# A change to a kernel

A Trainium2 kernel in Tile. Each change is traced through the code before it is run; then its result is given, and at the end why.

## The inputs

From the reference program:

~~~python
D_MODEL = 1024
BATCH = 1
SEQ = 256
DEPTH = 1
GRID_W = 64
CTX_LEN = 256
N_MIXERS = 3
MIX_SHORTCONV = 0
MIX_HYENA = 1
MIX_ATTN = 2
CONV_W = 3
EPS = 1e-6
HY_ORDER = 2
HY_EMB = 33
HY_BANDS = (HY_EMB - 1) // 2
HY_FILTER_HIDDEN = 64
HY_FAST_DECAY = 0.3
HY_SLOW_DECAY = 1.5
HY_TARGET = 1e-2
HEAD_DIM = 128
N_Q_HEADS = D_MODEL // HEAD_DIM
N_KV_HEADS = 2
Q_PER_KV = N_Q_HEADS // N_KV_HEADS
AXIS_DIM = HEAD_DIM // 2
ROPE_THETA = 10000.0
Q_BLOCK = 128
N_EXPERTS = 16
EC_CAPACITY_FACTOR = 2
D_EXPERT = D_MODEL
POOL_WIDTH = D_MODEL // 2
POOL_WINDOWS = (2, 4, 8, 16)
POOL_GROUPS = len(POOL_WINDOWS)
POOL_GROUP_DIM = POOL_WIDTH // POOL_GROUPS
HEAD_DIM_2 = 64
ATTN_WIDTH = D_MODEL - POOL_WIDTH
ATTN_HEADS = ATTN_WIDTH // HEAD_DIM_2
MIX_WIDTH = POOL_WIDTH + ATTN_WIDTH
MOBA_BLOCK = 256
MOBA_TOPK = 3
Q_CHUNK = 128
MEM_LEN = 256
XATTN_HEADS = 4
XATTN_HEAD_DIM = D_MODEL // XATTN_HEADS
D_FF = 2816
CONV_WIDTH = 3
_drawn_inputs = setup_inputs
def setup_inputs(seed=0):
    out = dict(first_inputs(seed))
    for name, value in second_inputs(seed + 1).items():
        if name != "x":
            out[name + "_2"] = value
    return out
def setup_inputs(seed=0):
    import zlib
    import numpy as np
    out = dict(_drawn_inputs(seed))
    spreads = {}
    factors = {'ada_b': 3.322,
     'norm_g': 3.599,
     'q_norm_g_2': 5.714,
     'k_norm_g_2': 5.043,
     'norm_xattn_g_2': 5.977,
     'norm_mem_g_2': 4.188,
     'xq_norm_g_2': 5.873,
     'xk_norm_g_2': 6.696,
     'conv_b_2': 64.0,
     'pool_scale_2': 8.0,
     'norm_ffn_g_2': 8.0}
    for name, (base, spread) in spreads.items():
        noise = np.random.default_rng([zlib.crc32(name.encode()), seed]).standard_normal(out[name].shape)
        drawn = base * np.exp(spread * noise) if base else spread * noise
        out[name] = jnp.asarray(drawn.astype(out[name].dtype))
    for name, factor in factors.items():
        out[name] = (out[name] * factor).astype(out[name].dtype)
    return out
~~~

## The kernel

This version passes the check below. Parts that the changes do not touch are left out, as marked.

~~~python
from contextlib import ExitStack
import concourse.bass as bass
import concourse.tile as tile
from concourse import mybir
from concourse._compat import with_exitstack
from concourse.bass import ds, ts
F32 = mybir.dt.float32
F32R = mybir.dt.float32r
BF16 = mybir.dt.bfloat16
AF = mybir.ActivationFunctionType
ALU = mybir.AluOpType
AX = mybir.AxisListType
PSUM = bass.MemoryType.PSUM
P = 128
S = 256
D = 1024
KT = D // P
NE = 16
CAP = 32
DFF = 2816
NF = DFF // P
EPS = 1e-6
POOL_WINDOWS = (2, 4, 8, 16)
VECS = [
# ... lines 25 to 38 left out
VOFF = {}
# ... lines 40 to 43 left out
NVEC = _n
COFF = {"ident": 0, "iota": 128, "cos": 160, "sin": 288, "inv": 416, "mask": 480}
NCONST = 608
class Pipe:
    def __init__(self, lag):
        self.lag = lag
        self.q = []
        self.due = []
    def add(self, prep, pe, post=None):
        got = prep() if prep else None
        self.q.append([pe, post, got])
        if len(self.q) > 1:
            self._ready(self.q[-2])
        while len(self.q) > self.lag:
            self._pop()
    def _ready(self, e):
        if e[2] is not None and e[2][-1] is not None:
            e[2][-1]()
            e[2] = (*e[2][:-1], None)
    def job(self, fn, *a):
        self.add(None, lambda: fn(*a))
    def later(self, n, fn, *a):
        self.due.append([n, fn, a])
    def _pop(self):
        self._ready(self.q[0])
        pe, post, got = self.q.pop(0)
        if got is None:
            pe()
        else:
            pe(*got[:-1])
        due, self.due = self.due, []
        for d in due:
            d[0] -= 1
        self.due = [d for d in due if d[0] > 0]
        if post:
            post()
        for d in due:
            if d[0] <= 0:
                d[1](*d[2])
    def flush(self):
        while self.q:
            self._pop()
        while self.due:
            due, self.due = self.due, []
            for d in due:
                d[1](*d[2])
@with_exitstack
def dit_blocks_kernel(
# ... lines 92 to 113 left out
    outT: bass.AP,
    dbg=None,
):
    nc = tc.nc
    mm = nc.tensor.matmul
    ctx.enter_context(tc.manual_schedule())
    cp = ctx.enter_context(tc.tile_pool(name="cp", bufs=1))
    wr = ctx.enter_context(tc.tile_pool(name="wr", bufs=5))
    sp = ctx.enter_context(tc.tile_pool(name="sp", bufs=3))
    pacc = ctx.enter_context(tc.tile_pool(name="pacc", bufs=4, space=PSUM))
    pb = ctx.enter_context(tc.tile_pool(name="pb", bufs=4, space=PSUM))
    sm = ctx.enter_context(tc.tile_pool(name="sm", bufs=2))
    pipe = Pipe(3)
    vec = cp.tile([P, NVEC], F32, name="vec")
    nc.scalar.dma_start(vec, vecs)
    resid = cp.tile([P, KT, S], F32, name="resid")
    nc.sync.dma_start(resid, xT)
    con = cp.tile([P, 480], F32, name="con")
    nc.scalar.dma_start(con, consts[:, 0:480])
    poolw = cp.tile([P, 4, P], F32, name="poolw")
    qkg = cp.tile([P, 4, 64], F32, name="qkg")
    def V(name, i=0, n=1):
        o = VOFF[name] + i
        return vec[:, o : o + n]
    def C(name, n, i=0):
        o = COFF[name] + i
        return con[:, o : o + n]
    gg = cp.tile([P, 2], F32, name="gg")
    nc.gpsimd.tensor_mul(gg, V("xq_norm_g_2", 0, 2), V("xk_norm_g_2", 0, 2))
    ident = C("ident", P)
    ones = cp.tile([P, 1], F32, name="ones")
    nc.gpsimd.memset(ones, 1.0)
    half = cp.tile([P, 16], F32, name="half")
    nc.gpsimd.memset(half, -0.5)
    identb = cp.tile([P, P], BF16, name="identb")
    nc.gpsimd.tensor_copy(identb, ident)
    maskb = cp.tile([P, P], BF16, name="maskb")
    def actA(n):
        return cp.tile([P, 2, KT, S], F32R, tag="actA", name=n)
    def actB(n):
        return cp.tile([P, 2, KT, S], F32R, tag="actB", name=n)
    def f(ap):
        return ap.bitcast(F32)
    uid = [0]
    def nm(s):
        uid[0] += 1
        return f"{s}_{uid[0]}"
    extra = []
    nload = [0]
    def load(src, pieces=1, cols=False):
        nload[0] += 1
        pool = extra[0] if extra and nload[0] % 6 == 0 else wr
        t = pool.tile([P, 4096], F32, tag=f"w_{pool.name}", name=nm("w"))
        t = t.rearrange("p (a b) -> p a b", b=src.shape[2])[:, 0 : src.shape[1]]
        n = src.shape[2 if cols else 1] // pieces
        for i in range(pieces):
            sl = (slice(None), slice(None), ts(i, n)) if cols else (slice(None), ts(i, n))
            nc.sync.dma_start(t[sl], src[sl])
        return t
    def load_cols(w, c0, pieces=1, cols=False):
        return load(w[:, c0 : c0 + 512].rearrange("(k p) n -> p k n", p=P), pieces, cols)
    def load_rows(w, r0, n=512, pieces=1):
        return load(w[r0 : r0 + n, :].rearrange("(k p) n -> p k n", p=P), pieces)
    def split_w(wap):
        a, b = wap.shape[1], wap.shape[2]
        hi = sp.tile([P, a, b], F32R, tag="whi", name=nm("whi"), bufs=4)
        lo = sp.tile([P, a, b], F32R, tag="wlo", name=nm("wlo"))
        nc.scalar.copy(hi, wap)
        return hi, lo, lambda: nc.vector.tensor_sub(lo, wap, f(hi))
    def bank(pool, n="b"):
        return pool.tile([P, 512], F32, tag=pool.name, name=nm(n))
    def products(ps, hi, lo, act, ks, k0, first, last, **kw):
        for part in (ks[:-1], ks[-1:]):
            for k in part:
                mm(ps, hi[:, k], act[:, 0, k0 + k], start=(first and k == ks[0]), stop=False, **kw)
                mm(ps, hi[:, k], act[:, 1, k0 + k], start=False, stop=False, **kw)
            for k in part:
                mm(ps, lo[:, k], act[:, 0, k0 + k], start=False, stop=(last and k == ks[-1]), **kw)
    def proj_chan(w, act, post, pool=None):
        pool = pool or pb
        box = []
        def pe(hi, lo):
            box.append(bank(pool)[:, 0:S])
            products(box[0], hi, lo, act, range(KT), 0, True, True)
        pipe.add(lambda: split_w(w), pe, lambda: post(box[0]))
    def proj_part(w, act, banks, ms, k0, post=None):
        n = w.shape[1]
        out = lambda m: banks[m % 4][:, ts(m // 4, S)]
        def pe(hi, lo):
            for i, m in enumerate(ms):
                products(
                    out(m), hi[:, :, ts(i, P)], lo[:, :, ts(i, P)], act, range(n), k0, k0 == 0 and m < 4, k0 + n == KT, skip_group_check=True
                )
        def fin():
            for m in ms:
                post(m, out(m))
        pipe.add(lambda: split_w(w), pe, fin if post else None)
    def proj_tok(w, act, post, pool=None):
        pool = pool or pb
        pss = []
        def piece(k2):
            def pe(hi, lo):
                if k2 == 0:
                    pss.extend(bank(pool) for _ in range(2))
                for i in range(2):
                    k = 2 * k2 + i
                    for t in range(2):
                        mm(pss[t], act[:, 0, k, ts(t, P)], hi[:, i], start=(k == 0), stop=False)
                        mm(pss[t], act[:, 1, k, ts(t, P)], hi[:, i], start=False, stop=False)
                for i in range(2):
                    k = 2 * k2 + i
                    for t in range(2):
                        mm(pss[t], act[:, 0, k, ts(t, P)], lo[:, i], start=False, stop=(k == KT - 1))
            def fin():
                if k2 == KT // 2 - 1:
                    for t in range(2):
                        post(t, pss[t])
            pipe.add(lambda: split_w(w[:, 2 * k2 : 2 * k2 + 2]), pe, fin)
        return [lambda k2=k2: piece(k2) for k2 in range(KT // 2)]
    def square(src):
        sq = sm.tile([P, S], F32, tag="sq", name=nm("sq"))
        nc.scalar.activation(sq, src, AF.Square)
        return sq
    def add_square(total, src, first):
        if first:
            nc.scalar.activation(total, src, AF.Square)
        else:
            nc.gpsimd.tensor_add(total, total, square(src))
    def sum_sq(ssp, sq, first=True, last=True):
        for t in range(2):
            mm(ssp[:, t : t + 1], sq[:, ts(t, P)], ones, start=(first and t == 0), stop=last, skip_group_check=True)
    def rstd_of(ss, scale, n):
        a = sm.tile([P, n], F32, tag=f"rs_a{n}", name=nm("rsa"))
        nc.vector.tensor_scalar(a, ss, scale, EPS, ALU.mult, ALU.add)
        r = sm.tile([P, n], F32, tag=f"rs_r{n}", name=nm("rsr"))
        nc.gpsimd.tensor_tensor(r, a, half[:, 0:n], ALU.pow)
        return r
    def bcast_cols(ps, r):
        for t in range(2):
            mm(ps[:, ts(t, P)], r[:, t : t + 1].to_broadcast([P, P]), ident, start=True, stop=True)
    def rstd_bcast(r):
        ps = bank(pb)
        bcast_cols(ps[:, 0:S], r)
        rb = sm.tile([P, S], F32, tag="rb", name=nm("rb"), bufs=1)
        nc.vector.tensor_copy(rb, ps[:, 0:S])
        return rb
    def split_act(act, k, src):
        nc.scalar.copy(act[:, 0, k], src)
        nc.vector.tensor_sub(act[:, 1, k], src, f(act[:, 0, k]))
    def split_scaled(act, k, src, col):
        nc.scalar.activation(act[:, 0, k], src, AF.Copy, scale=col)
        def low():
            nc.vector.scalar_tensor_tensor(act[:, 1, k], src, col, f(act[:, 0, k]), ALU.mult, ALU.subtract)
        return low
    mcol = cp.tile([P, 48], F32, name="mcol")
    siluc = cp.tile([P, 8], F32, name="siluc")
# ... lines 270 to 272 left out
    mo = moe.enter_context(tc.tile_pool(name="mo", bufs=1))
    with (
        tc.tile_pool(name="pa", bufs=1) as pa,
        tc.tile_pool(name="pa2", bufs=2) as pa2,
        tc.tile_pool(name="wx", bufs=1) as wx,
    ):
        extra.append(wx)
        def ada_load(g, q, pieces=1):
            return load(ada_w[256 * q : 256 * q + 256, 2048 * g : 2048 * g + 2048].rearrange("(k p) n -> p k n", p=P), pieces)
        ada_ps = {}
        rows = {}
        def ada_piece(g, q, w):
# ... lines 285 to 296 left out
            if q == 3:
                rows[g] = pa2.tile([P, 512], F32, tag="rows", name=nm("rows"), bufs=1)
                nc.vector.tensor_copy(rows[g], ada_ps[g])
        def ada_turn(g):
            tp = bank(pacc, "adat")
            for b in range(4):
                nc.tensor.transpose(tp[:, ts(b, P)], rows[g][:, ts(b, P)], ident)
            nc.vector.tensor_add(
                mcol[:, 16 * g : 16 * g + 16].rearrange("p (j b) -> p j b", b=4),
                tp.rearrange("p (b j r) -> p j b r", b=4, j=4)[:, :, :, 0],
                V("ada_b", 16 * g, 16).rearrange("p (j b) -> p j b", b=4),
            )
        w_ada = [ada_load(0, q, 1 + q // 3) for q in range(4)]
        w_c0 = load_cols(sc_w_in, 1024, pieces=4, cols=True)
        mask = pa.tile([P, P], F32, name="mask")
        rtr = pa.tile([P, KT, NE], F32, name="rtr")
        xn = f(actB("xn")[:, 0])
        tot = pa2.tile([P, S], F32, tag="tot", name="tot0")
        for k in range(KT):
            add_square(tot, resid[:, k], k == 0)
        ada_piece(0, 0, w_ada[0])
        ssp = bank(pb, "ss")
        sum_sq(ssp, tot)
        ada_piece(0, 1, w_ada[1])
# ... lines 321 to 326 left out
        gm = pa.tile([P, 8], F32, name="gm1")
        nc.vector.scalar_tensor_tensor(gm, mcol[:, SC1 : SC1 + 8], 1.0, V("norm_g", 0, 8), ALU.add, ALU.mult)
        h = actA("h")
        def norm1():
            tt = {}
            for k in range(KT + 2):
                if k < KT:
                    nc.scalar.activation(h[:, 0, k], xn[:, k], AF.Identity, scale=gm[:, k : k + 1], bias=mcol[:, SH1 + k : SH1 + k + 1])
                    tt[k] = pa2.tile([P, S], F32, tag="ht", name=nm("ht"), bufs=3)
                    nc.gpsimd.tensor_scalar(tt[k], xn[:, k], gm[:, k : k + 1], mcol[:, SH1 + k : SH1 + k + 1], ALU.mult, ALU.add)
                if k >= 2:
                    nc.vector.tensor_sub(h[:, 1, k - 2], tt[k - 2], f(h[:, 0, k - 2]))
# ... lines 339 to 341 left out
        def post_c(m, ps):
            cs[m] = pa2.tile([P, S], F32, tag="c", name=nm("c"), bufs=4)
            nc.scalar.copy(cs[m], ps)
        pads = [pa.tile([P, S + 2], F32, name=f"pad{i}") for i in range(2)]
# ... lines 346 to 348 left out
        def post_v(m, ps):
            p = pads[m % 2]
            nc.vector.tensor_mul(p[:, 1 : S + 1], cs[m], ps)
            y = pa2.tile([P, S], F32, tag="y", name=nm("y"), bufs=4)
            nc.vector.tensor_scalar_mul(y, p[:, 0:S], V("sc_conv", m))
            for j in range(1, 3):
                nc.vector.scalar_tensor_tensor(y, p[:, j : j + S], V("sc_conv", 8 * j + m), y, ALU.mult, ALU.add)
            ys[m] = y
        def post_b(m, ps):
            if not z:
                z.append(actB("z"))
            zt = pa2.tile([P, S], F32, tag="zt", name=nm("zt"))
            nc.vector.tensor_mul(zt, ys[m], ps)
            split_act(z[0], m, zt)
        gm2 = pa.tile([P, 8], F32, name="gm2")
        rg = pa.tile([P, KT, NE], F32, name="rg")
        lbias = pa.tile([P, NE], F32, name="lbias")
        tot = pa2.tile([P, S], F32, tag="tot", name="tot1")
        psums = {}
        def post_lat(m, ps):
            nc.vector.scalar_tensor_tensor(resid[:, m], ps, mcol[:, G1 + m : G1 + m + 1], resid[:, m], ALU.mult, ALU.add)
            if m < KT - 1:
                add_square(tot, resid[:, m], m == 0)
            else:
                psums["sq"] = square(resid[:, m])
        def lat_logits(m):
            if m == 0:
                psums["lg"] = bank(pacc, "lg")
            for t in range(2):
                mm(
                    psums["lg"][:, ts(t, NE)],
                    resid[:, m, ts(t, P)],
                    rg[:, m],
                    start=(m == 0 and t == 0),
                    stop=(m == KT - 1),
                    skip_group_check=True,
                )
        def router_gain():
            nc.vector.scalar_tensor_tensor(gm2, mcol[:, SC2 : SC2 + 8], 1.0, V("norm_g", 8, 8), ALU.add, ALU.mult)
            nc.vector.tensor_mul(rg, rtr, gm2.rearrange("p (k e) -> p k e", e=1).to_broadcast([P, KT, NE]))
            lb = bank(pacc, "lb")
            for k in range(KT):
                mm(lb[:, 0:NE], mcol[:, SH2 + k : SH2 + k + 1].to_broadcast([P, P]), rtr[:, k], start=(k == 0), stop=(k == KT - 1))
            nc.vector.tensor_copy(lbias, lb[:, 0:NE])
            nc.gpsimd.tensor_copy(maskb, mask)
        def lat_end():
            psums["ss"] = bank(pacc, "ss")
            sum_sq(psums["ss"], tot, True, False)
            sum_sq(psums["ss"], psums["sq"], False, True)
        n = 0
        for hf in range(2):
            for c0, post in ((1024, post_c), (2048, post_v), (0, post_b)):
                w = load_cols(sc_w_in, c0 + 512 * hf) if n else w_c0
                wa = ada_load((n - 1) // 4 + 1, (n - 1) % 4) if n else None
                for i in range(4):
                    m = 4 * hf + i
                    proj_chan(w[:, :, ts(i, P)], h, lambda ps, m=m, post=post: post(m, ps))
                    if n == 0 and i == 0:
                        norm1()
                        nc.scalar.dma_start(mask, consts[:, 480:608])
                        nc.scalar.dma_start(rtr, router.rearrange("(k p) e -> p k e", p=P))
                    if wa is not None and i == 2:
                        pipe.job(ada_piece, (n - 1) // 4 + 1, (n - 1) % 4, wa)
                        if n == 5:
                            pipe.job(ada_turn, 1)
                n += 1
        w_so = [load_cols(sc_w_out, 0)]
        wa = [ada_load(2, 1), ada_load(2, 2)]
        w_so.append(load_cols(sc_w_out, 512))
        wa.append(ada_load(2, 3))
        for m in range(KT):
            proj_chan(w_so[m // 4][:, :, ts(m % 4, P)], z[0], lambda ps, m=m: post_lat(m, ps))
            if m in (0, 2, 4):
                pipe.job(ada_piece, 2, 1 + m // 2, wa[m // 2])
            if m == 5:
                pipe.add(None, lambda: ada_turn(2), router_gain)
            if m == 6:
                for i in range(4):
                    pipe.job(lat_logits, i)
        for i in range(4, KT):
            pipe.job(lat_logits, i)
        pipe.job(lat_end)
        pipe.flush()
        extra.clear()
        if dbg: dbg("lat1", resid)
        rc = rstd_of(psums["ss"][:, 0:2], 1.0 / D, 2)
        logit = pa.tile([P, 2, NE], F32, name="logit")
        for t in range(2):
            nc.vector.scalar_tensor_tensor(logit[:, t], psums["lg"][:, ts(t, NE)], rc[:, t : t + 1], lbias, ALU.mult, ALU.add)
        rbp = bank(pb)
        bcast_cols(rbp[:, 0:S], rc)
        mx = pa.tile([P, 2], F32, name="mx")
        nc.vector.reduce_max(mx, logit, axis=AX.X)
        nmx = pa.tile([P, 2], F32, name="nmx")
        nc.vector.tensor_scalar_mul(nmx, mx, -1.0)
        rb = sm.tile([P, S], F32, tag="rb", name=nm("rb"), bufs=1)
        nc.vector.tensor_copy(rb, rbp[:, 0:S])
        ex = pa.tile([P, 2, NE], F32, name="ex")
        sums = pa.tile([P, 2], F32, name="sums")
        for t in range(2):
            nc.scalar.activation(ex[:, t], logit[:, t], AF.Exp, bias=nmx[:, t : t + 1], accum_out=sums[:, t : t + 1])
        rsum = pa.tile([P, 2], F32, name="rsum")
        nc.vector.reciprocal(rsum, sums)
        aff = mo.tile([P, 2, NE], F32, name="aff")
        for t in range(2):
            nc.vector.tensor_scalar_mul(aff[:, t], ex[:, t], rsum[:, t : t + 1])
        at_ps = bank(pb, "at")
        for t in range(2):
            nc.tensor.transpose(at_ps[0:NE, ts(t, P)], aff[:, t], ident)
        cur = pa2.tile([NE, S], F32, tag="cur", name="cur0")
# ... lines 459 to 461 left out
        for k in range(KT):
            t = pa2.tile([P, S], F32, tag="ht", name=nm("ht"), bufs=3)
            nc.gpsimd.tensor_mul(t, resid[:, k], rb)
            nc.scalar.activation(h2[:, k], t, AF.Identity, scale=gm2[:, k : k + 1], bias=mcol[:, SH2 + k : SH2 + k + 1])
        for q in range(2):
            for t in range(2):
                tp = bank(pb, "tp")
                for i in range(4):
                    nc.tensor.transpose(tp[:, ts(i, P)], h2[:, 4 * q + i, ts(t, P)], ident)
                nc.scalar.copy(h2t[:, t, ts(q, 512)], tp)
        for r in range(CAP // 8):
            m8 = pa.tile([NE, 8], F32, name=f"m8_{r}")
            nc.vector.max(m8, cur)
            nxt = pa2.tile([NE, S], F32, tag="cur", name=f"cur{r + 1}")
            nc.vector.match_replace(nxt, m8, cur, -1.0)
            cur = nxt
        sel = pa.tile([NE, S], F32, name="sel")
        nc.vector.tensor_scalar(sel, cur, 0.0, None, ALU.is_lt)
        cs_ = pa.tile([NE, S], F32, name="cs_")
        nc.vector.tensor_tensor_scan(cs_, sel, sel, 0.0, ALU.add, ALU.bypass)
        nc.vector.tensor_mul(cs_, cs_, sel)
        sl_ps = bank(pacc, "sl")
        for t in range(2):
            nc.tensor.transpose(sl_ps[:, ts(t, NE)], cs_[:, ts(t, P)], ident[0:NE, 0:NE])
        slot = pa.tile([P, 2, NE], F32, name="slot")
        nc.vector.tensor_copy(slot.rearrange("p t e -> p (t e)"), sl_ps[:, 0 : 2 * NE])
        if dbg: dbg("slot", slot); dbg("aff", aff)
        onehot = [mo.tile([P, 2, 4, CAP], F32, name=f"onehot{i}") for i in range(4)]
# ... lines 490 to 497 left out
    mx = moe.enter_context(tc.tile_pool(name="mx", bufs=1))
    xs = [mx.tile([P, KT, 4 * CAP], F32, name=f"xs{i}") for i in range(4)]
    def gather(q):
        for k4 in range(2):
            ps = bank(pb, "gx")
            for i in range(4):
                for t in range(2):
# ... lines 505 to 516 left out
    def mem_norm():
        w = load(memT)
        ssm = bank(pb, "ssm")
        for k in range(KT):
            sum_sq(ssm, square(w[:, k]), k == 0, k == KT - 1)
        mrb = rstd_bcast(rstd_of(ssm[:, 0:2], 1.0 / D, 2))
        m_act.append(actB("m_act"))
        for k in range(KT):
            nc.vector.scalar_tensor_tensor(w[:, k], w[:, k], V("norm_mem_g_2", k), mrb, ALU.mult, ALU.mult)
            split_act(m_act[0], k, w[:, k])
    def mem_keys(q):
        if q == 0:
            kvt[0] = cp.tile([P, 2, KT, S], F32, tag="actA", name="kvt")
        xkT = kvt[0][:, 0]
        w = load_cols(w_xkv, 512 * q)
        def post_xk(m, ps):
            nc.vector.tensor_scalar_mul(xkT[:, m], ps, gg[:, m % 2 : m % 2 + 1])
            sqk[m] = square(ps)
        def norm(head):
            ssk = bank(pb, "ssk")
            for i in range(2):
                sum_sq(ssk, sqk[2 * head + i], i == 0, i == 1)
            r = rstd_of(ssk[:, 0:2], 1.0 / 256, 2)
            bp = bank(pb, "bk")[:, 0:S]
            bcast_cols(bp, r)
            for i in range(2):
                nc.vector.tensor_mul(xkT[:, 2 * head + i], xkT[:, 2 * head + i], bp)
# ... lines 544 to 550 left out
    def mem_values(q):
        xv = kvt[0][:, 1].rearrange("p k s -> p (k s)").rearrange("p (t d) -> p t d", t=2)
        w = load_cols(w_xkv, 1024 + 512 * q)
        for j in proj_tok(w, m_act[0], lambda t, ps: nc.scalar.copy(xv[:, t, ts(q, 512)], ps)):
            j()
        pipe.flush()
    def gathers():
        for q in range(1, 4):
            gather(q)
# ... lines 560 to 565 left out
    with tc.tile_pool(name="pe", bufs=2) as pe:
        acc = [bank(pacc, "acc") for _ in range(4)]
        for e in range(NE):
            q4, e4 = e // 4, e % 4
            stp = bank(pb, "stp")
            rep = pe.tile([P, 2, P], F32, tag="rep", name=nm("rep"))
# ... lines 572 to 593 left out
            st = pe.tile([P, S], F32R, tag="st", name=nm("st"))
            nc.vector.tensor_copy(st, stp[:, 0:S])
            gcol = pe.tile([P, 1], F32, tag="gcol", name=nm("gcol"))
            nc.vector.tensor_copy(gcol, stp[:, S : S + 1])
            sil = pe.tile([P, 256], F32, tag="sil", name=nm("sil"))
            nc.scalar.activation(sil, gu[:, 0], AF.Silu)
            hid = pe.tile([P, 256], F32, tag="hid", name=nm("hid"))
# ... lines 601 to 604 left out
            hT = pe.tile([P, 256], F32, tag="hT", name=nm("hT"))
            nc.vector.tensor_copy(hT, tp[:, 0:256])
            yp = bank(pb, "yp")
            for hf in range(2):
                wt = load_rows(w_downe[e], 512 * hf, pieces=4 if e == NE - 1 and hf else 1)
                for i in range(4):
                    k = 4 * hf + i
                    for j in range(4):
                        mm(
                            yp[32 * j : 32 * j + 32, 0:256],
                            hT[:, (k % 2) * P + (k // 2) * CAP : (k % 2) * P + (k // 2) * CAP + CAP],
                            wt[:, i, ts(j, 256)],
                            start=(k == 0),
                            stop=(k == KT - 1),
                        )
            y = [pe.tile([P, 256], F32R, tag=f"y{i}", name=nm("y")) for i in range(2)]
            nc.scalar.activation(y[0], yp[:, 0:256], AF.Copy, scale=gcol)
            nc.vector.scalar_tensor_tensor(y[1], yp[:, 0:256], gcol, f(y[0]), ALU.mult, ALU.subtract)
            for j in range(4):
                for c2 in range(2):
                    for i in range(2):
                        mm(
                            acc[j][:, ts(c2, 256)],
                            y[i][32 * j : 32 * j + 32, ts(c2, P)],
                            st[32 * j : 32 * j + 32, :],
                            start=(e == 0 and c2 == 0 and i == 0),
                            stop=(e == NE - 1 and i == 1),
                            skip_group_check=True,
                        )
            if e in beside:
# ... lines 635 to 639 left out
    tp_ = tl.enter_context(tc.tile_pool(name="tp", bufs=1))
    def actC(n):
        return tp_.tile([P, 2, KT, S], F32R, tag="actC", name=n)
    rcb = {}
    totals = {}
    def finish_latent(key, act, gain):
        totals[key] = tp_.tile([P, S], F32, tag="tot", name=f"tot_{key}")
        low = []
        def post(m, ps):
            if key == "mix":
                nc.vector.scalar_tensor_tensor(resid[:, m], ps, mcol[:, G2 + m : G2 + m + 1], resid[:, m], ALU.mult, ALU.add)
            else:
                nc.vector.tensor_add(resid[:, m], ps, resid[:, m])
            low.append(split_scaled(act, m, resid[:, m], V(gain, m)))
            if m:
                low.pop(0)()
            add_square(totals[key], resid[:, m], m == 0)
            if m == KT - 1:
                low.pop(0)()
        return post
    def latent_rstd(key):
        ssp = bank(pb, "ss")
        sum_sq(ssp, totals[key])
        rcb[key] = rstd_of(ssp[:, 0:2], 1.0 / D, 2)
    with tc.tile_pool(name="mi", bufs=1) as px, tc.tile_pool(name="mi2", bufs=2) as px2:
        cosg = px.tile([P, 2, 2, 64], F32, name="cosg")
        sing = px.tile([P, 2, 2, 64], F32, name="sing")
# ... lines 667 to 669 left out
        qT = px.tile([P, 4, S], F32, name="qT")
        kT = px.tile([P, 4, S], F32, name="kT")
        vt = px.tile([P, 2, 512], F32, name="vt")
        wk = load_cols(w_in, 1024, pieces=4)
        wq, wv, wu = (load_cols(w_in, c) for c in (512, 1536, 0))
        def hd(ap):
            return ap.rearrange("p (h d) -> p h d", d=64)
        def big(n):
            return px2.tile([P, 512], F32, tag="big", name=nm(n), bufs=5)
        xg = actB("xg")
        post_moe = finish_latent("mix", xg, "norm_mix_g_2")
        def lat2(m):
            post_moe(m, acc[m // 2][:, ts(m % 2, 256)])
        def rstd_mix_b():
            rcb["b"] = rstd_bcast(rcb["mix"])
        turned = {}
        def post_qk(which, t, ps):
# ... lines 687 to 690 left out
            ss = px2.tile([P, 8], F32, tag="ss8", name=nm("ss8"))
            cb = cosg[:, t, which].rearrange("p (h d) -> p h d", h=1)
            sb = sing[:, t, which].rearrange("p (h d) -> p h d", h=1)
            box = []
            def norm():
                nc.vector.reduce_sum(ss, hd(t1), axis=AX.X)
                box.append(rstd_of(ss, 1.0 / 64, 8))
            def rope():
                nc.vector.tensor_mul(hd(raw), hd(raw), box[0].rearrange("p (h d) -> p h d", d=1).to_broadcast([P, 8, 64]))
                t2 = big("t2")
                nc.gpsimd.tensor_mul(hd(t2)[:, :, 0:32], hd(raw)[:, :, 32:64], sb[:, :, 0:32].to_broadcast([P, 8, 32]))
                nc.gpsimd.tensor_mul(hd(t2)[:, :, 32:64], hd(raw)[:, :, 0:32], sb[:, :, 32:64].to_broadcast([P, 8, 32]))
                nc.vector.tensor_mul(hd(t1), hd(raw), cb.to_broadcast([P, 8, 64]))
                box.append(t2)
            def fin():
                nc.vector.tensor_add(t1, t1, box[1])
                turned[which, t] = t1
            pipe.later(1, norm)
            pipe.later(2, rope)
            pipe.later(3, fin)
        def turn_qk(which, t):
            tp = bank(pb, "qkT")
            for i in range(4):
                nc.tensor.transpose(tp[:, ts(i, P)], turned[which, t][:, ts(i, P)], ident)
            nc.scalar.copy((kT if which else qT)[:, :, ts(t, P)], tp.rearrange("p (i n) -> p i n", i=4))
        kj = proj_tok(wk, xg, lambda t, ps: pipe.later(1, post_qk, 1, t, ps))
        qj = proj_tok(wq, xg, lambda t, ps: post_qk(0, t, ps), pool=pacc)
        vj = proj_tok(wv, xg, lambda t, ps: nc.scalar.activation(vt[:, t], ps, AF.Copy, scale=rcb["mix"][:, t : t + 1]), pool=pacc)
        pooled = {}
        def post_u(g, ps):
            win = POOL_WINDOWS[g]
            u = px2.tile([P, 16 + S], F32, tag="u", name=nm("u"), bufs=4)
# ... lines 723 to 726 left out
            while step < win:
                n = px2.tile([P, 16 + S], F32, tag="win", name=nm("win"))
# ... lines 729 to 732 left out
            nc.gpsimd.tensor_mul(s[:, 16:32], s[:, 16:32], C("inv", 16, 16 * g))
            nc.gpsimd.tensor_scalar(s[:, 32:], s[:, 32:], 1.0 / win, None, ALU.mult)
            nc.gpsimd.tensor_sub(u[:, 16:], s[:, 16:], u[:, 16:])
            pooled[g] = u[:, 16:]
        cat = actC("cat")
        def pool_mix(g):
            ps = bank(pb, "pool")[:, 0:S]
            mm(ps, poolw[:, g], pooled[g], start=True, stop=True)
            pipe.later(1, split_scaled(cat, g, ps, V("pool_scale_2", g)))
        st_ = {}
        def scores(hp):
            sps = [bank(pacc, "s") for _ in range(2)]
            for t in range(2):
                for i in range(2):
                    o = sps[i][:, P * t : P * t + P * (t + 1)]
                    mm(o, qT[ts(i, 64), hp, ts(t, P)], kT[ts(i, 64), hp, 0 : P * (t + 1)], start=True, stop=False, skip_group_check=True)
                for i in range(2):
                    mm(sps[i][:, 2 * P * t : 2 * P * t + P], identb, maskb, start=False, stop=True, skip_group_check=True)
            mxs = px2.tile([P, 4], F32, tag="mxs", name=nm("mxs"))
            for i in range(2):
# ... lines 753 to 756 left out
            sums = px2.tile([P, 4], F32, tag="sums", name=nm("sums"))
# ... lines 758 to 763 left out
        def diag(hp):
            pr, sums = st_[hp]
            nc.vector.reciprocal(sums, sums)
            dg = px2.tile([P, 4, P], F32, tag="dg", name=nm("dg"), bufs=1)
            for c in range(4):
                nc.vector.tensor_scalar_mul(dg[:, c], ident, sums[:, c : c + 1])
            st_[hp] = pr, dg
        def turn_p(hp):
            pr, dg = st_[hp]
            st_[hp] = []
            for i in range(2):
                tp = bank(pb, "pT")
                for b in range(3):
                    mm(tp[:, ts(b, P)], pr[i][:, ts(b, P)], dg[:, 2 * i + (b > 0)], start=True, stop=True)
                pT = big("pT")
                if i:
                    nc.scalar.copy(pT[:, 0 : 3 * P], tp[:, 0 : 3 * P])
                else:
                    nc.vector.tensor_copy(pT[:, 0 : 3 * P], tp[:, 0 : 3 * P])
                st_[hp].append(pT)
        def weigh(hp):
            o_ps = bank(pb, "o")
            for i in range(2):
                h0 = 128 * hp + 64 * i
                mm(o_ps[ts(i, 64), 0:S], vt[:, 0, h0 : h0 + 64], st_[hp][i][:, 0:S], start=True, stop=False, skip_group_check=True)
            for i in range(2):
                h0 = 128 * hp + 64 * i
                mm(o_ps[ts(i, 64), P:S], vt[:, 1, h0 : h0 + 64], st_[hp][i][:, S : S + P], start=False, stop=True, skip_group_check=True)
            split_act(cat, 4 + hp, o_ps[:, 0:S])
        def uj(g):
            proj_chan(wu[:, :, ts(g, P)], xg, lambda ps: post_u(g, ps))
        job = pipe.job
        for k2 in range(4):
            kj[k2]()
            lat2(2 * k2)
            lat2(2 * k2 + 1)
        job(latent_rstd, "mix")
        if dbg: dbg("lat2", resid)
        qj[0]()
# ... lines 803 to 830 left out
        job(weigh, 1)
        xg2 = actB("xg2")
        post_wo = finish_latent("x", xg2, "norm_xattn_g_2")
        w_o = [load_cols(w_out, 512 * q) for q in range(2)]
        wo_acc = [bank(pacc, "woa") for _ in range(4)]
        def wo(m, k0):
            proj_part(w_o[m // 4][:, k0 : k0 + 4, ts(m % 4, P)], cat, wo_acc, [m], k0, post_wo if k0 else None)
        job(pool_mix, 1)
        job(turn_p, 2)
# ... lines 840 to 855 left out
    with tc.tile_pool(name="cx", bufs=1) as px, tc.tile_pool(name="cx2", bufs=2) as px2:
        for m in range(3, KT):
            wo(m, 4)
        if dbg: pipe.flush(); dbg("lat3", resid)
        rc2 = px.tile([P, 2], F32, name="rc2")
        xqT = px.tile([P, KT, S], F32, name="xqT")
        scq = px.tile([P, 4, 2], F32, name="scq")
        def rstd_x():
            latent_rstd("x")
            nc.vector.tensor_mul(rc2, rcb["x"], rcb["x"])
        def post_xq(m, ps):
            nc.vector.tensor_copy(xqT[:, m], ps)
            if m % 2 == 0:
                sqk[m // 2] = px2.tile([P, S], F32, tag="sqk", name=nm("sqk"))
            add_square(sqk[m // 2], ps, m % 2 == 0)
        def xq_sums(head):
            ssq = bank(pb, "ssq")
            sum_sq(ssq, sqk[head])
            t = px2.tile([P, 2], F32, tag="t2", name=nm("t2"))
            nc.vector.tensor_mul(t, ssq[:, 0:2], rc2)
            r = rstd_of(t, 1.0 / 256, 2)
            pipe.later(1, lambda: nc.vector.scalar_tensor_tensor(scq[:, head], r, 1.0 / 16, rcb["x"], ALU.mult, ALU.mult))
        def xscores(head):
            sps = bank(pb, "xs").rearrange("p (t n) -> p t n", t=2)
            for t in range(2):
                for i in range(2):
                    mm(sps[:, t], xqT[:, 2 * head + i, ts(t, P)], xkT[:, 2 * head + i], start=(i == 0), stop=(i == 1))
            mxs = px2.tile([P, 2], F32, tag="mxs", name=nm("mxs"))
            nc.vector.reduce_max(mxs, sps, axis=AX.X)
            nc.vector.scalar_tensor_tensor(mxs, mxs, -1.0, scq[:, head], ALU.mult, ALU.mult)
            pr = px2.tile([P, 2, S], F32, tag="pr", name=nm("pr"))
            sums = px2.tile([P, 2], F32, tag="sums", name=nm("sums"))
            for t in range(2):
                c = slice(t, t + 1)
                nc.scalar.activation(pr[:, t], sps[:, t], AF.Exp, bias=mxs[:, c], scale=scq[:, head, c], accum_out=sums[:, c])
            def norm():
                nc.vector.reciprocal(sums, sums)
                dg = px2.tile([P, 2, P], F32, tag="dg", name=nm("dg"))
                for t in range(2):
                    nc.vector.tensor_scalar_mul(dg[:, t], ident, sums[:, t : t + 1])
                st_[head] = pr, dg
            pipe.later(1, norm)
        def xturn(head):
            pr, dg = st_[head]
            tp = bank(pb, "xpT")
            for b in range(2):
                for t in range(2):
                    mm(tp[:, b * S + t * P : b * S + t * P + P], pr[:, t, ts(b, P)], dg[:, t], start=True, stop=True)
            pT = px2.tile([P, 2, S], F32, tag="pT", name=nm("pT"))
            nc.scalar.copy(pT.rearrange("p b s -> p (b s)"), tp)
            st_[head] = pT
        def xweigh(head):
            for i in range(2):
                o_ps = bank(pb, "xo")[:, 0:S]
                for b in range(2):
                    mm(o_ps, xv[:, b, 256 * head + P * i : 256 * head + P * i + P], st_[head][:, b], start=(b == 0), stop=(b == 1))
                split_act(oact, 2 * head + i, o_ps)
        oact = actC("oact")
        w_q = [load_cols(w_xq, 512 * q) for q in range(2)]
        def xq(m):
            proj_chan(w_q[m // 4][:, :, ts(m % 4, P)], xg2, lambda ps: post_xq(m, ps))
        xq(0)
        xq(1)
        job(rstd_x)
        xq(2)
        job(xq_sums, 0)
        xq(3)
        job(xscores, 0)
        xq(4)
        job(xq_sums, 1)
        xq(5)
        job(xturn, 0)
        job(xscores, 1)
        xq(6)
        job(xq_sums, 2)
        job(xweigh, 0)
        xq(7)
        job(xturn, 1)
        job(xscores, 2)
        w_o2 = [load_cols(w_xo, 512 * q) for q in range(2)]
        xo_acc = [bank(pacc, "xoa") for _ in range(4)]
        xg3 = actB("xg3")
        post_xo = finish_latent("f", xg3, "norm_ffn_g_2")
        def xo(m):
            proj_part(w_o2[m // 4][:, 0:4, ts(m % 4, P)], oact, xo_acc, [m], 0)
        def xo4(q, k0):
            proj_part(w_o2[q][:, k0 : k0 + 2], oact, xo_acc, range(4 * q, 4 * q + 4), k0, post_xo if k0 == 6 else None)
        job(xweigh, 1)
        job(xq_sums, 3)
        xo(0)
        xo(1)
        job(xscores, 3)
        job(xturn, 2)
        xo(2)
        xo(3)
        xo(4)
        job(xweigh, 2)
        job(xturn, 3)
        xo(5)
        xo(6)
        xo(7)
        job(xweigh, 3)
        xo4(0, 4)
        xo4(1, 4)
        xo4(0, 6)
    with tc.tile_pool(name="fp", bufs=2) as fp:
        xo4(1, 6)
        if dbg: pipe.flush(); dbg("lat4", resid)
        acc = None
        cvs = {}
        hds = {}
        def rstd_f_b():
            rcb["fb"] = rstd_bcast(rcb["f"])
        def post_up(fi, a, ps):
            if a == 0:
                cvs[fi] = fp.tile([P, 2, S], F32, tag="cv", name=nm("cv"), bufs=3)
            cv = cvs[fi]
            ch = a * NF + fi
            u = fp.tile([P, S], F32, tag="u", name=nm("u"), bufs=3)
            nc.vector.tensor_mul(u, ps, rcb["fb"])
            nc.scalar.activation(cv[:, a], u, AF.Identity, scale=V("conv_w_2", 88 + ch), bias=V("conv_b_2", ch))
            def taps():
                nc.vector.scalar_tensor_tensor(cv[:, a, 1:S], u[:, 0 : S - 1], V("conv_w_2", 44 + ch), cv[:, a, 1:S], ALU.mult, ALU.add)
                nc.vector.scalar_tensor_tensor(cv[:, a, 2:S], u[:, 0 : S - 2], V("conv_w_2", ch), cv[:, a, 2:S], ALU.mult, ALU.add)
                if a == 0:
                    nc.scalar.activation(cv[:, 0], cv[:, 0], AF.Silu)
                else:
                    nc.vector.tensor_mul(cv[:, 0], cv[:, 0], cv[:, 1])
                    hds[fi] = fp.tile([P, 2, 1, S], F32R, tag="hd", name=nm("hd"), bufs=4)
                    split_act(hds[fi], 0, cv[:, 0])
            pipe.later(1, taps)
        def down_pe(fi, hi, lo):
            h_ = hds[fi]
            for m in range(8):
                o = acc[m // 2][:, ts(m % 2, 256)]
                mm(o, hi[:, m], h_[:, 0, 0], start=(fi == 0 and m % 2 == 0), stop=False, skip_group_check=True)
                mm(o, hi[:, m], h_[:, 1, 0], start=False, stop=False, skip_group_check=True)
                mm(o, lo[:, m], h_[:, 0, 0], start=False, stop=(fi == NF - 1), skip_group_check=True)
        wds = {}
        def down(fi):
            if fi % 4 == 0:
                wds[fi // 4] = load_rows(w_down, P * fi, min(512, DFF - P * fi))
            pipe.add(
                lambda: split_w(wds[fi // 4][:, fi % 4].rearrange("p (m n) -> p m n", m=8)),
                lambda hi, lo: down_pe(fi, hi, lo),
            )
        for fi in range(NF):
            if fi % 2 == 0:
                t = wr.tile([P, 4096], F32, tag="w_wr", name=nm("w"))
                wt = t.rearrange("p (k n) -> p k n", k=KT)
                for a in range(2):
                    nc.sync.dma_start(
                        wt[:, :, ts(a, 256)],
                        w_up[:, a * DFF + P * fi : a * DFF + P * fi + 256].rearrange("(k p) n -> p k n", p=P),
                    )
            for a in range(2):
                c0 = a * 256 + (fi % 2) * P
                def post(ps, fi=fi, a=a):
                    if fi:
                        post_up(fi, a, ps)
                    else:
                        pipe.later(3 - 2 * a, post_up, fi, a, ps)
                proj_chan(wt[:, :, c0 : c0 + P], xg3, post)
                if fi == 0:
                    job((latent_rstd, rstd_f_b)[a], *(("f",) if a == 0 else ()))
            if fi == 1:
                acc = [bank(pacc, "facc") for _ in range(4)]
            if fi >= 2:
                down(fi - 2)
        down(NF - 2)
        down(NF - 1)
        pipe.flush()
        for m in range(KT):
            o = fp.tile([P, S], F32, tag="o", name=nm("o"), bufs=8)
            nc.vector.tensor_add(o, acc[m // 2][:, ts(m % 2, 256)], resid[:, m])
            (nc.sync if m % 2 else nc.scalar).dma_start(outT[ts(m, P), :], o)
def _constants():
    import numpy as np
    con = np.zeros((P, NCONST), np.float32)
    con[:, 0:128] = np.eye(P, dtype=np.float32)
    q, k = np.arange(P)[:, None], np.arange(P)[None, :]
    con[:, 480:608] = np.where(k <= q, 0.0, -1e30)
    con[:, 128:160] = np.arange(1, CAP + 1, dtype=np.float32)
    inv = np.float32(10000.0) ** (-np.arange(32, dtype=np.float32) / np.float32(32))
    ang = np.arange(S, dtype=np.float32)[:, None] * inv[None, :]
    cos, sin = np.cos(ang), np.sin(ang)
    for t in range(2):
        sl = slice(P * t, P * t + P)
        con[:, 160 + 64 * t : 224 + 64 * t] = np.concatenate([cos[sl], cos[sl]], 1)
        con[:, 288 + 64 * t : 352 + 64 * t] = np.concatenate([-sin[sl], sin[sl]], 1)
    for g, w in enumerate(POOL_WINDOWS):
        con[:, 416 + 16 * g : 432 + 16 * g] = 1.0 / np.minimum(np.arange(16) + 1, w)
    return con
def _prepare(inputs):
    import numpy as np
    a = {k: np.asarray(v) for k, v in inputs.items()}
    cols = lambda v: np.ascontiguousarray(v).reshape(-1, P).T
    tr = lambda x: np.ascontiguousarray(x[0].T.reshape(KT, P, S).transpose(1, 0, 2))
    qg, kg = a["q_norm_g_2"][0], a["k_norm_g_2"][0]
    swap = lambda g: np.concatenate([g[32:], g[:32]])
    return {
        "xT": tr(a["x"]),
        "memT": tr(a["mem_2"]),
        "vecs": np.ascontiguousarray(np.concatenate([cols(a[n]) for n, _ in VECS], axis=1)),
        "consts": _constants(),
        "qk_g": np.stack([qg, kg, swap(qg), swap(kg)])[None],
        "ada_w": a["ada_w"][0],
        "sc_w_in": a["sc_w_in"][0],
# ... lines 1064 to 1077 left out
def kernel(**inputs):
# ... lines 1079 to 1081 left out
    arrays = _prepare(inputs)
    nc = bacc.Bacc("TRN2", target_bir_lowering=False, num_devices=1)
    args = [
        nc.dram_tensor(f"in_{n}", v.shape, mybir.dt.from_np(v.dtype), kind="ExternalInput").ap() for n, v in arrays.items()
    ]
    out = nc.dram_tensor("outT", (D, S), F32, kind="ExternalOutput").ap()
    with tile.TileContext(nc) as tc:
        dit_blocks_kernel(tc, *args, out)
    r = run_bass_kernel_spmd(nc, [{f"in_{n}": v for n, v in arrays.items()}], core_ids=[0])
    return np.ascontiguousarray(r.results[0]["outT"].T)[None]
~~~

## The check

Each version is built for the chip and then run in the instruction-level simulator with its race detector on. The run must end, and the outputs must be finite and agree with the reference within bounds. A version can fail by a data race, a semaphore race, a deadlock, NaN or inf, wrong values, a read of memory that it has not written, or a refusal by the build. The simulator fills memory that was never written with NaN and refuses most reads of bytes that still belong to an earlier tile. Tile gives a tile its slot at its first write; tiles of one tag take their slots in the order in which the code first writes them, while other ready work may be reordered; a deadlock over slots is found when the kernel is built. The race detector takes semaphore waits and drains, with what follows from them, as order. Queue order serves between TensorE's matmuls and transposes, except in the row-tile case below; on another engine it does not order a compute instruction's write after an earlier compute instruction's read, whatever the distance. It also counts as data races, when nothing orders them, two engines on one PSUM bank and 32-partition quadrant, reads included; two matmuls from different row tiles of one tiling mode into one bank and quadrant; and two Pool instructions in which different Q7 cores both read or both write the same 16 partitions, the cores being counted from each operand's start partition. A wait on an engine's compute instruction covers its earlier compute instructions. Most reads of SBUF or PSUM bytes last written under another tensor's name are refused, padding included.

## Change 1, to the kernel above

~~~diff
--- before.py
+++ after.py
@@ -182,20 +182,31 @@
         return hi, lo, lambda: nc.vector.tensor_sub(lo, wap, f(hi))
     def bank(pool, n="b"):
         return pool.tile([P, 512], F32, tag=pool.name, name=nm(n))
-    def products(ps, hi, lo, act, ks, k0, first, last, **kw):
-        for part in (ks[:-1], ks[-1:]):
+    def products(ps, hi, lo, act, ks, k0, first, last, parts=(0, 1), **kw):
+        for i in parts:
+            part = (ks[:-1], ks[-1:])[i]
             for k in part:
                 mm(ps, hi[:, k], act[:, 0, k0 + k], start=(first and k == ks[0]), stop=False, **kw)
                 mm(ps, hi[:, k], act[:, 1, k0 + k], start=False, stop=False, **kw)
             for k in part:
                 mm(ps, lo[:, k], act[:, 0, k0 + k], start=False, stop=(last and k == ks[-1]), **kw)
-    def proj_chan(w, act, post, pool=None):
-        pool = pool or pb
-        box = []
+    held = []
+    def proj_chan(w, act, post, hold=False):
         def pe(hi, lo):
-            box.append(bank(pool)[:, 0:S])
-            products(box[0], hi, lo, act, range(KT), 0, True, True)
-        pipe.add(lambda: split_w(w), pe, lambda: post(box[0]))
+            ps = bank(pb)[:, 0:S]
+            args = ps, hi, lo, act, range(KT), 0, True, True
+            products(*args, parts=(0,))
+            held.append((args, post))
+        def fin():
+            while not hold and held:
+                held.pop(0)()
+        def pe_all(hi, lo):
+            pe(hi, lo)
+            if not hold:
+                for i, (args, p) in enumerate(held):
+                    products(*args, parts=(1,))
+                    held[i] = lambda p=p, ps=args[0]: p(ps)
+        pipe.add(lambda: split_w(w), pe_all, fin)
     def proj_part(w, act, banks, ms, k0, post=None):
         n = w.shape[1]
         out = lambda m: banks[m % 4][:, ts(m // 4, S)]
@@ -913,7 +924,7 @@
         oact = actC("oact")
         w_q = [load_cols(w_xq, 512 * q) for q in range(2)]
         def xq(m):
-            proj_chan(w_q[m // 4][:, :, ts(m % 4, P)], xg2, lambda ps: post_xq(m, ps))
+            proj_chan(w_q[m // 4][:, :, ts(m % 4, P)], xg2, lambda ps: post_xq(m, ps), hold=m == 0)
         xq(0)
         xq(1)
         job(rstd_x)
@@ -940,18 +951,18 @@
             proj_part(w_o2[m // 4][:, 0:4, ts(m % 4, P)], oact, xo_acc, [m], 0)
         def xo4(q, k0):
             proj_part(w_o2[q][:, k0 : k0 + 2], oact, xo_acc, range(4 * q, 4 * q + 4), k0, post_xo if k0 == 6 else None)
+        xo(0)
         job(xweigh, 1)
         job(xq_sums, 3)
-        xo(0)
         xo(1)
+        xo(2)
         job(xscores, 3)
         job(xturn, 2)
-        xo(2)
         xo(3)
         xo(4)
         job(xweigh, 2)
+        xo(5)
         job(xturn, 3)
-        xo(5)
         xo(6)
         xo(7)
         job(xweigh, 3)
@@ -1011,19 +1022,22 @@
             for a in range(2):
                 c0 = a * 256 + (fi % 2) * P
                 def post(ps, fi=fi, a=a):
-                    if fi:
+                    n = {(0, 0): 3, (0, 1): 3, (1, 0): 1}.get((fi, a))
+                    if n:
+                        pipe.later(n, post_up, fi, a, ps)
+                    else:
                         post_up(fi, a, ps)
-                    else:
-                        pipe.later(3 - 2 * a, post_up, fi, a, ps)
-                proj_chan(wt[:, :, c0 : c0 + P], xg3, post)
-                if fi == 0:
-                    job((latent_rstd, rstd_f_b)[a], *(("f",) if a == 0 else ()))
+                proj_chan(wt[:, :, c0 : c0 + P], xg3, post, hold=fi == 0 and a == 0)
+                if fi == 0 and a:
+                    job(latent_rstd, "f")
+                if fi == 1 and a == 0:
+                    job(rstd_f_b)
             if fi == 1:
                 acc = [bank(pacc, "facc") for _ in range(4)]
-            if fi >= 2:
-                down(fi - 2)
-        down(NF - 2)
-        down(NF - 1)
+            if fi >= 3:
+                down(fi - 3)
+        for fi in range(NF - 3, NF):
+            down(fi)
         pipe.flush()
         for m in range(KT):
             o = fp.tile([P, S], F32, tag="o", name=nm("o"), bufs=8)
~~~

### Trace

**Step 1. Hunks in order.**
- H1: `products` gains `parts`. `proj_chan` loses `pool` and gains `hold`, with a shared `held` list. It touches tag `pb` (4 banks), `whi` (4 slots) and `wlo` (3 slots).
- H2: `xq(0)` passes `hold=True`. It touches the reads of `xg2` and the banks of the first two query projections.
- H3: `xo(0)`, `xo(2)` and `xo(5)` move earlier among the `xweigh`, `xscores` and `xturn` jobs. It touches `oact` (tag `actC`, one slot) and the `xo_acc` banks.
- H4: in the FFN, `post` delays three `post_up` calls; U(0,0) is held; `latent_rstd` and `rstd_f_b` move; `down` lags by three instead of two. It touches `pb` banks, `u` (3), `cv` (3), `hd` (4).

**Step 2. H1, index arithmetic.** With `ks = range(8)`, part 0 is k = 0..6 and part 1 is k = 7. Part 0 starts the group at k = 0 through `start=(first and k == ks[0])` and never sets stop. Part 1 sets stop at `k == ks[-1]` = 7 on the lo product and never sets start. Callers of `products` without `parts`, such as `proj_part`, get (0, 1), the same order as before. A held group stays in its own 2 KiB bank, so the `first_mm` of the next group, which the Trainium skill's PSUM page says clears bits over one bank and the quadrants written, does not clear the held one. The arithmetic is intact.

**Step 3. H1, the `held` list.** Without hold, `pe_all` runs part 0, appends one entry, runs part 1 at once and replaces the entry by a lambda; `fin` pops and calls it. The lambda binds `p=p, ps=args[0]`, so late binding does no harm. With hold, the entry stays a tuple until the next non-hold `pe_all`, which replaces every entry before its `fin` calls any. No tuple is called. Printed callers pass no `pool`; `mem_keys` is partly left out, so its call cannot be confirmed.

**Step 4. H2, slots of the held weights.** The lag is 3. Adds run X0, X1, rstd_x, X2, sums0, X3, scores0, X4. X0 pops at the add of X2, and X1 at the add of sums0; X1's pop issues X0's part 1. Does a reuse of X0's `whi` slot come earlier? Four slots on is X4, prepared three adds later. For `wlo`, three slots on is X3, whose subtraction runs by `_ready` at the add of scores0, also after. `post_xq(0)` and `post_xq(1)` then run together before `xq_sums(0)`, which pops after rstd_x and X2. Both squares are in `sqk[0]` by then. This hunk closes.

**Step 5. H3, first moved entry.** Old order: `job(xweigh, 1)`, `job(xq_sums, 3)`, `xo(0)`. New order: `xo(0)`, `job(xweigh, 1)`, `job(xq_sums, 3)`. What does `xo(0)` read? `proj_part(w_o2[m // 4][:, 0:4, ts(m % 4, P)], oact, xo_acc, [m], 0)` has `n = w.shape[1]` = 4 and k0 = 0, so `products` runs ks = range(4): `act[:, 0, k]` and `act[:, 1, k]` for k = 0, 1, 2, 3.

Who writes those? `xweigh(head)` ends each i with `split_act(oact, 2 * head + i, o_ps)`. Head 0 writes k = 0, 1; head 1 writes k = 2, 3.

**Step 6. H3, does the pipe reorder it?** `_pop` takes `self.q.pop(0)`, a strict FIFO. Entries near the place: xweigh0, X7, xturn1, xscores2, xo0, xweigh1, xq_sums3, xo1. The pe of xo0 is therefore called before that of xweigh1. `xo` gives no post and delays no matmul; `xweigh` does its matmuls and its `split_act` inside the job itself, with no earlier call for head 1. Head 1's probabilities are turned only two entries before.

So at xo0 the products with k = 2 and k = 3 read `oact[:, 0, 2]`, `oact[:, 1, 2]`, `oact[:, 0, 3]`, `oact[:, 1, 3]`, none of them yet written under that name. Tile tracks dependences from the order of the traced code: it can make the later write wait for this read, but has no earlier write for the read to wait on. Running `split_act(oact, 2, ...)` first would violate the write-after-read edge.

**Step 7. What those bytes hold.** `oact = actC("oact")` shares tag `actC` in `tp_`, which has bufs=1, with `cat`. The slot passes to `oact` at its first write, in xweigh(0), after the last read of `cat`. Chunks 2 and 3 then hold bytes last written as `cat`. Here the matmul's read of bytes last written under another tensor's name is refused. Were it allowed, the accumulation would take `cat` values; the refusal comes before any comparison.

**Step 8. The rest of H3.** xo(1) follows xweigh(1) and reads only k < 4, so it is sound. xo(2) to xo(7) also read only k < 4. The xo4 calls with k0 = 4 and 6 come after `job(xweigh, 3)`. Bank starts hold too: `k0 == 0 and m < 4` clears each bank in xo(0..3), and xo(4..7) come later. Only xo(0) is misplaced.

**Step 9. H4, delays and banks.** Pops run U00, U01, latent_rstd, U10, rstd_f_b, U11. U01's `fin` registers both fi = 0 posts with 3; they fall due at rstd_f_b, as does U10's with 1, after its pe has set `rcb["fb"]`. Live `pb` banks there: U00, U01, U10 plus the bank of `rstd_bcast`, four; the `ss` bank is free once `rstd_of` has read it. Slots come from a free pool, so four suffice.

**Step 10. H4, `u` slots.** Three `post_up` calls fill the three `u` slots at rstd_f_b. U11's pop calls `post()` before the due taps, so a fourth `u` is asked for in code before taps of U00 have been written. Is that a cycle? The taps need no new `u` slot and free `u` of U00. If ready Vector work may pass the blocked multiply, it resolves; under a strictly in-order Vector queue it would deadlock at the build. The stated freedom to reorder ready work favours resolution, though `tc.manual_schedule()` leaves some risk.

**Step 11. H4, `hd`.** `down(0)` is added after U31, and the taps that write `hds[3]` run as due work after down(0)'s pe. Four slots hold fi 0..3, and `hds[4]` comes after down(0) has freed one. The final loop covers `down(19)` to `down(21)`, so all 22 are done.

**Step 12. Weighing.** The read in step 6 is certain on every schedule, since it follows from traced order. The `u` pressure of step 10 is only possible; if it blocked, the build would report a deadlock first. The forecast is a refused read of `oact` chunks 2 and 3 by xo(0), before `xweigh(1)` has written them.

Verdict before the run: it reads memory that it has not written, or goes out of bounds (chance of passing: 3 in 100).

### Result

The version deadlocked.

~~~text
DeadlockException: Deadlock detected!
Tile u_941_6582 (needed by I-6583, InstTensorTensor from kernel.py::986) is waiting for a slot of tag 'u' of pool 'fp' (bufs=3); all of that tag's slots are held by u_934_6543, u_935_6546, u_937_6550.
Tile w_1006_7095 (needed by I-7096, InstDMACopy from kernel.py::1018) is waiting for a slot of tag 'w_wr' of pool 'wr' (bufs=5); all of that tag's slots are held by w_1002_7059, w_925_6501, w_949_6636, w_954_6673, w_980_6886.
If the tiles on a line above must be live at the same time, raise bufs= for their tag or give some of them another tag.
  line 1102, in kernel: with tile.TileContext(nc) as tc:
~~~

## Trying a fix

Step 10 found it: u_934, u_935, u_937 are the three rstd_f_b fills, u_941 is U11's, and Vector runs in order. The w_wr line is backlog. Four u slots keep the delays. Step 6's early xo(0) also needs to follow xweigh(1).

~~~diff
--- before.py
+++ after.py
@@ -952,6 +952,6 @@
         def xo4(q, k0):
             proj_part(w_o2[q][:, k0 : k0 + 2], oact, xo_acc, range(4 * q, 4 * q + 4), k0, post_xo if k0 == 6 else None)
+        job(xweigh, 1)
         xo(0)
-        job(xweigh, 1)
         job(xq_sums, 3)
         xo(1)
@@ -983,5 +983,5 @@
             cv = cvs[fi]
             ch = a * NF + fi
-            u = fp.tile([P, S], F32, tag="u", name=nm("u"), bufs=3)
+            u = fp.tile([P, S], F32, tag="u", name=nm("u"), bufs=4)
             nc.vector.tensor_mul(u, ps, rcb["fb"])
             nc.scalar.activation(cv[:, a], u, AF.Identity, scale=V("conv_w_2", 88 + ch), bias=V("conv_b_2", ch))
~~~

U11 gets the fourth slot, and the three taps that follow free theirs before U20 asks for one. The slot adds 1 KiB per partition: fp then holds about 26 KiB, below the 32 KiB or more printed for the earlier mi pools. With xweigh(1) ahead, xo(0) finds chunks 0 to 3 written; xo(1) still separates xq_sums(3) from xscores(3). A left-out line or an unseen ordering fault is the remaining risk. Chance of passing: 88 in 100.

The patched version passed the check.

The run confirms that the two edits together end the deadlock and give right outputs in the simulator; the patched version was not run on a chip. The `w_wr` line went without an edit to `wr`. The patch is a cure: it keeps the delays and the held groups, costs one `u` slot of space and gives up the place of `xo(0)` ahead of `xweigh(1)`; `xo(0)` still comes before `xq_sums(3)`, earlier than in the original. The `xo(0)` fault was never run alone.

## Why change 1 failed

The deciding rule comes from the message: a new tile waits while every slot of its tag is held. `_pop` runs `post()` ahead of its due work, so the multiply stands before the `taps` that would free a slot. The message shows that the `taps` did not pass the multiply, since all three `u` slots are still held; that `tc.manual_schedule()` is the reason is inferred. The original kernel delayed two calls, so the next pop took the third and last slot.

The rule for `xo(0)` is traced order: a read has no write to wait on when its writer is traced later.

On a chip. The build stops while the instructions are being ordered, so no program exists and nothing reaches a chip.

The trace in hindsight. Step 10 went wrong. It found the exact place, "a fourth `u` is asked for in code before taps of U00 have been written", then held that "the stated freedom to reorder ready work favours resolution". It did not follow up `tc.manual_schedule()`, which it named itself as a risk, and step 12 ranked the deadlock as only possible and forecast the other failure.

Steps 5 to 7 found a second fault that the code's order supports: `xo(0)` reads `oact` chunks 2 and 3 before head 1's `split_act`. No run reached it, because the build stopped first, and the patched version no longer has it. The counts in steps 4, 9 and 11 hold on recount.

To carry over. When a change delays more callbacks to one pop of a software pipe under `tc.manual_schedule()`, count the tiles of each tag held when the next `post()` runs, before the due work that frees them, add those that this `post()` asks for, and compare the sum with `bufs`.
